# Gated attention and mLSTM layer with paged block-sparse cache for samples

A Trainium2 kernel in raw Bass, and a series of changes to it. Each change is traced through the code, then its result is given.

Each engine runs its own program inside one `nc.Block`, and semaphores alone order them. The Tensor engine calls `project` for 8 query heads, 64 body slots (four jobs of sixteen chunks) and 40 closing slots, with weights passing through eight raw slots and split into a high part by Scalar and a low part by Vector. Beside the projections, a schedule indexed by the slot number `g` serves eight batches of cached pages: Pool loads key pages into four slots and value pages into eight, Vector scores the key pages and selects blocks, Pool forms the maxima, Scalar takes exponentials and the Tensor engine accumulates the value products in `pv`. Vector first raises the counters `k_used` and `v_used` to 4 and 8, and they then rise by one per consumed page, so a load into a slot waits for its previous page. In the closing slots the cached result is merged with each sample's own token through `epi`, gated, and projected to `y`.

## The inputs

The reference program's inputs, by name, type and shape:

~~~text
x_prompt: float32 [1, 256, 1024]
x_sample: float32 [8, 1, 1024]
cache_k: float32 [1, 80, 128, 8, 128]
cache_v: float32 [1, 80, 128, 8, 128]
page_table: int32 [8, 8]
state_mlstm_C: float32 [1, 8, 4, 256, 256]
state_mlstm_n: float32 [1, 8, 4, 256]
state_mlstm_m: float32 [1, 8, 4]
norm_w: float32 [1, 1024]
w_in: float32 [1, 1024, 11272]
b_gates: float32 [1, 8]
q_norm_w: float32 [1, 128]
k_norm_w: float32 [1, 128]
mh_norm_w: float32 [1, 256]
w_proj_attn: float32 [1, 1024, 1024]
w_proj_mlstm: float32 [1, 1024, 1024]
w_out: float32 [1, 1024, 1024]
~~~

## The kernel

This version passes the check below. Parts that the changes do not touch are left out, as marked.

~~~python
from contextlib import ExitStack
import numpy as np
import concourse.bass as bass
from concourse import mybir
F32 = mybir.dt.float32
F32R = mybir.dt.float32r
I32 = mybir.dt.int32
ALU = mybir.AluOpType
ACT = mybir.ActivationFunctionType
AX = mybir.AxisListType
ds = bass.ds
P = 128
LO = 32
D = 1024
SEQ = 256
NB = 8
T = SEQ + NB
KC = D // P
HEADS = 8
HD = 128
MH = 4
MHD = 256
EC = MHD // P
PAST = 1024
PAGE = 128
PAGES = PAST // PAGE
BLOCK = 256
PPB = BLOCK // PAGE
NBLK = PAST // BLOCK
TOPK = 3
ROT = HD // 4
THETA = 500000.0
EPS = 1e-6
SCALE = HD ** -0.5
BIG = 1e30
AQ, AK, AV, AZ, MQ, MK, MV, MO, MZ, GA, GM, GATES = (D * i for i in range(12))
GROUPS = [AK, MQ, MK, MV, AV, MO, AZ, MZ]
CHUNKS = 2 * len(GROUPS)
WRAW = 8
WSPLIT = 4
AHEAD = 3
LOW = AHEAD - 1
KSLOTS = 4
VSLOTS = 8
CSLOTS = NB
JOBS = 4
BLANKS = 6
C_ID, C_ONE, C_EPS, C_PICKB, C_FIRST = 0, 128, 256, 257, 288
C_ROT, C_MASK, C_TRIT, C_COS, C_SIN, C_RANK, C_END = (
    288, 416, 800, 928, 928 + T, 928 + 2 * T, 928 + 2 * T + 32)
GW = LO + MH
VG = 4
VW = D // VG
VC = 32
BODY = JOBS * CHUNKS
LAST = BODY + 5 * KC
SUMS, SELECT, SHIFT, EXP, TOTAL, GATHER = range(6)
LAGS = (9, 10, 11, 12, 14, 20)
STARTS = [2 + 9 * b for b in range(NB - 1)]
KEYS = [[s + p for p in range(PAGES)] for s in STARTS] + [[65, 66, 68, 69, 71, 72, 74, 75]]
STEPS = [[s + lag for lag in LAGS] for s in STARTS] + [[77, 78, 79, 80, 81, 85]]
VISITS = [[s + 13 + 2 * p for p in range(PAGES // 2)] for s in STARTS] + [[82, 84]]
LOADS = [[]] + [[VISITS[b - 1][p // 2] for p in range(PAGES)] for b in range(1, NB)]
def due(g, step):
    for b in range(NB):
        if g == STEPS[b][step]:
            return b
    return None
def key_page(g):
    for b in range(NB):
        if g in KEYS[b]:
            return b * PAGES + KEYS[b].index(g)
    return None
def value_visit(g):
    for b in range(NB):
        for p, slot in enumerate(VISITS[b]):
            if g == slot:
                return b, p, PAGES // len(VISITS[b])
    return None
def value_loads(g):
    return [b * PAGES + p for b in range(1, NB) for p in range(PAGES) if g == LOADS[b][p]]
class Chain:
    def __init__(self, eng, sem):
        self.eng, self.sem, self.n = eng, sem, 0
    def link(self, ins):
        self.n += 1
        ins.then_inc(self.sem, 1)
        self.eng.wait_ge(self.sem, self.n)
    def step(self, ins):
        self.n += 1
        ins.then_inc(self.sem, 1)
    def join(self):
        self.eng.wait_ge(self.sem, self.n)
def build(nc, a, o):
    ctx = ExitStack()
    with ctx:
        def sb(name, shape, dt=F32):
            return ctx.enter_context(nc.sbuf_tensor(name, shape, dt))
        def sem(name):
            return ctx.enter_context(nc.semaphore(name))
# ... lines 101 to 181 left out
        pj = [ctx.enter_context(nc.psum_tensor(f"pj{i}", [P, 512], F32)) for i in range(2)]
        wk = [ctx.enter_context(nc.psum_tensor(f"wk{i}", [P, 512], F32)) for i in range(4)]
        pa = [ctx.enter_context(nc.psum_tensor(f"pa{i}", [P, 512], F32)) for i in range(2)]
# ... lines 185 to 210 left out
        yout = xsq
        wins = pairs[:, :, NBLK - 1:, :]
        lost = pairs[:, :, :, :].rearrange("p k n h -> p (k n h)")[:, (NBLK - 2) * HEADS:(NBLK - 2) * HEADS + (NBLK - 1) * (2 * NBLK - 2) * HEADS]\
            .rearrange("p (k n h) -> p k n h", k=NBLK - 1, h=HEADS)[:, :, 0:NBLK, :]
        whole = gpad[:, :, :]
        others = bass.AP(whole.tensor, whole.offset + HEADS, [whole.ap[0], [HEADS, NBLK - 1], [HEADS, NBLK], [1, HEADS]])
        boot, boot_c, boot_r, boot_n, boot_g = sem("boot"), sem("boot_c"), sem("boot_r"), sem("boot_n"), sem("boot_g")
        boot_x = [sem(f"boot_x{i}") for i in range(4)]
        blank, blank_eye = sem("blank"), sem("blank_eye")
        xsq_act, xsq_dve, xn_ready = sem("xsq_act"), sem("xsq_dve"), sem("xn_ready")
        n_ps, n_ready = sem("n_ps"), sem("n_ready")
        row_put, row_load, q_put = sem("row_put"), sem("row_load"), sem("q_put")
        q_row = [sem(f"q_row{i}") for i in range(2)]
        q_spread, row_spread = sem("q_spread"), sem("row_spread")
        wload = [sem(f"wload{i}") for i in range(WRAW)]
        whi_ready, wlo_ready = sem("whi_ready"), sem("wlo_ready")
        kload = [sem(f"kload{i}") for i in range(KSLOTS)]
        vload = [sem(f"vload{i}") for i in range(VSLOTS)]
        cload = [sem(f"cload{i}") for i in range(CSLOTS // 2)]
# ... lines 230 to 253 left out
        q_dram = nc.dram_tensor("q_dram", (NB, D), F32, kind="Internal").ap()
        rows_dram = nc.dram_tensor("rows_dram", (MH, 2 * SEQ), F32, kind="Internal").ap()
        block = ctx.enter_context(nc.Block())
        @block.sync
        def _(sp):
            def load_w(n):
                if n >= WRAW:
                    sp.wait_ge(proj, n - WRAW + 1)
                sp.dma_start(wraw[:, n % WRAW].rearrange("p k c -> p (k c)"), a["weights"][n]).then_inc(wload[n % WRAW], 16)
            def load_states(j, h):
                if j:
                    sp.wait_ge(cstore[h], 16 * j)
                sp.dma_start(cslot[:, 2 * h:2 * h + 2].rearrange("p b c e -> p (b c e)"),
                             a["states"][j, :, 2 * h * EC * MHD:2 * (h + 1) * EC * MHD]).then_inc(cload[h], 16)
# ... lines 268 to 308 left out
        def _(pool):
            for odd in range(2):
                pool.memset(prob[:, odd, PAGES * HEADS:], 0.0).then_inc(blank, 1)
            pool.memset(qmask[:, :, :], 0.0).then_inc(blank, 1)
            pool.memset(mvs2[:, :].bitcast(F32), 0.0).then_inc(blank, 1)
            pool.memset(eye2[:, :].bitcast(F32), 0.0).then_inc(blank_eye, 1)
            pool.dma_start(ptab[:, :], a["page_table"].rearrange("(o b) n -> o (b n)", o=1)).then_inc(table_load, 16)
# ... lines 316 to 318 left out
            for row in (0, LO):
                pool.tensor_copy(eye2[row:row + NB, :], ident[row:row + NB, row:row + NB]).then_inc(blank, 1)
            def page(cache, tile, s, used):
                phys = pool.value_load(ptab[0:1, ds(s, 1)], min_val=0, max_val=cache.shape[1] - 1)
                pool.wait_ge(used, s + 1)
                src = cache[0, ds(phys, 1)].rearrange("o t h d -> t (o h d)")
                return pool.dma_start(tile, src)
            def keys(s):
                page(a["cache_k"], kpages[:, s % KSLOTS, :], s, k_used).then_inc(kload[s % KSLOTS], 16)
            def values(s):
                page(a["cache_v"], vpages[:, s % VSLOTS, :], s, v_used).then_inc(vload[s % VSLOTS], 16)
            def queries(b):
                if b >= 2:
                    pool.wait_ge(k_used, KSLOTS + PAGES * (b - 1))
                pool.dma_start(qbc[0:1, b % 2, :], q_dram[b:b + 1, :]).then_inc(q_row[b % 2], 16)
            def spread_queries(b):
                pool.wait_ge(q_row[b % 2], 16 * ((b + 1) // 2))
                nc.gpsimd.partition_broadcast(qbc[:, b % 2, :], qbc[0:1, b % 2, :]).then_inc(q_spread, 1)
            def decay_rows(j):
                if j:
                    pool.wait_ge(n_ps, j)
                    pool.wait_ge(va_ready, j)
                    pool.wait_ge(h_ready, j)
                pool.dma_start(wt[0:1, 0:SEQ], rows_dram[j:j + 1, 0:SEQ]).then_inc(row_load, 16)
                pool.dma_start(emt[0:1, :], rows_dram[j:j + 1, SEQ:2 * SEQ]).then_inc(row_load, 16)
            def spread_rows(j):
                pool.wait_ge(row_load, 32 * (j + 1))
                nc.gpsimd.partition_broadcast(wt[:, 0:SEQ], wt[0:1, 0:SEQ]).then_inc(row_spread, 1)
                nc.gpsimd.partition_broadcast(emt, emt[0:1, :]).then_inc(row_spread, 1)
            pool.wait_ge(proj, 2)
            for s in range(KSLOTS):
                keys(s)
            for s in range(VSLOTS - 1):
                values(s)
            pool.wait_ge(rows_ready, 1)
            pool.dma_start(rows_dram, rows[:, :, :].rearrange("p a t -> p (a t)")).then_inc(row_put, 16)
            pool.wait_ge(row_put, 16)
            decay_rows(0)
            spread_rows(0)
            pool.wait_ge(qs_ready, 2)
            pool.dma_start(q_dram, qs[:, :]).then_inc(q_put, 16)
            nc.gpsimd.partition_broadcast(qbc[:, 0, :], qs[0:1, :]).then_inc(q_spread, 1)
            pool.wait_ge(q_put, 16)
            queries(1)
            pool.wait_ge(q_spread, 1)
            values(VSLOTS - 1)
            for g in range(LAST):
# ... lines 366 to 368 left out
                    nc.gpsimd.partition_all_reduce(gmax[:, b, :], mx[:, b % 2, :], P, bass.bass_isa.ReduceOp.max).then_inc(gmax_ready, 1)
                s = key_page(g)
                if s is not None:
                    if s + KSLOTS < NB * PAGES:
                        keys(s + KSLOTS)
                    if s % PAGES == 0 and 2 <= s // PAGES + 1 < NB:
                        queries(s // PAGES + 1)
                    if s % PAGES == 2 and s // PAGES + 1 < NB:
                        spread_queries(s // PAGES + 1)
                for s in value_loads(g):
                    values(s)
                if g % CHUNKS == 13 and g // CHUNKS + 1 < JOBS:
                    decay_rows(g // CHUNKS + 1)
                if g % CHUNKS == 14 and g // CHUNKS + 1 < JOBS:
                    spread_rows(g // CHUNKS + 1)
        @block.tensor
        def _(pe):
            mm = nc.tensor.matmul
            def tr(out, in_, rows_):
                return nc.tensor.transpose(out, in_, ident[0:rows_, 0:rows_])
            pe.wait_ge(blank, 3)
            for _ in range(BLANKS):
                mm(wk[3][:, 0:NB * VC], qmask[:, 0, 0:P], qmask[:, 0, :], start=True, stop=True)
# ... lines 392 to 400 left out
            last.then_inc(gate_ps, 1)
            def project(bank, n, src, parts=None):
                pe.wait_ge(whi_ready, n + 1)
                q = n % WSPLIT
                if src is mrg2 and parts:
                    pe.wait_ge(wlo_ready, n + 1)
                    for k in range(KC):
                        pe.wait_ge(parts, k + 1)
                        mm(bank[:, 0:T], whi[:, q, k, :], src[:, 0, k, :], start=(k == 0), stop=False)
                        mm(bank[:, 0:T], wlo[:, n % WRAW, k, :], src[:, 0, k, :], start=False, stop=False)
                        last = mm(bank[:, 0:T], whi[:, q, k, :], src[:, 1, k, :], start=False, stop=(k == KC - 1))
                    last.then_inc(proj, 1)
                    return
                if parts:
                    for k in range(KC):
                        pe.wait_ge(xhi_ready, k // 2 + 1)
                        mm(bank[:, 0:T], whi[:, q, k, :], src[:, 0, k, :], start=(k == 0), stop=False)
                    pe.wait_ge(wlo_ready, n + 1)
                    for k in range(KC):
                        mm(bank[:, 0:T], wlo[:, n % WRAW, k, :], src[:, 0, k, :], start=False, stop=False)
                    for k in range(KC):
                        pe.wait_ge(parts, k + 1)
                        last = mm(bank[:, 0:T], whi[:, q, k, :], src[:, 1, k, :], start=False, stop=(k == KC - 1))
                    last.then_inc(proj, 1)
                    return
                for k in range(KC):
                    for g in range(2):
                        mm(bank[:, 0:T], whi[:, q, k, :], src[:, g, k, :], start=(k == 0 and g == 0), stop=False)
                pe.wait_ge(wlo_ready, n + 1)
                for k in range(KC):
                    last = mm(bank[:, 0:T], wlo[:, n % WRAW, k, :], src[:, 0, k, :], start=False, stop=(k == KC - 1))
                last.then_inc(proj, 1)
            def norm_sums(ss, ro, i, src):
                mm(ss[:, 0:T], ones, sq[:, i, :], start=True, stop=True)
                mm(ro[:, 0:T], rot, src, start=True, stop=True).then_inc(norm_ps, 1)
            for h in range(HEADS + 1):
                if h < HEADS:
                    if h >= 2:
                        pe.wait_ge(evac, h - 1)
                    project(pj[h % 2], h, xn2, parts=xlo_ready if h == 0 else None)
                if h >= 1:
                    g = h - 1
                    pe.wait_ge(evac, g + 1)
                    if g == 0:
                        pe.wait_ge(boot_r, 16)
                    if g >= 2:
                        pe.wait_ge(q_ready, g - 1)
                    norm_sums(wk[2 * (g % 2)], wk[2 * (g % 2) + 1], g % 2, qT[:, g, :])
            def query_rows(bank, first):
                for h in range(first, first + 4):
                    last = tr(bank[0:NB, (h - first) * P:(h - first + 1) * P], qT[:, h, SEQ:T], P)
                last.then_inc(qs_ps, 1)
            def keys_side(j, i):
                if i in (1, 3):
                    n = i // 2
                    pe.wait_ge(evac, HEADS + j * CHUNKS + n + 1)
                    if n == 0:
                        pe.wait_ge(c_ready, NB * j - 2) if j else pe.wait_ge(q_ready, HEADS)
                        pe.wait_ge(attg_ready, 2 * j)
                    else:
                        pe.wait_ge(c_ready, NB * j) if j else pe.wait_ge(qs_ready, 2)
                        pe.wait_ge(mrs_ready, j + 1)
                    norm_sums(wk[2 * n], wk[2 * n + 1], n, kT[:, n, :])
                if i in (4, 6):
                    n = i // 2 - 2
                    pe.wait_ge(kT_ready, 2 * j + n + 1)
                    mm(wk[n][:, 0:P], qT[:, 2 * j + n, 0:P], kT[:, n, 0:P], start=True, stop=True)
                    mm(wk[n][:, P:384], qT[:, 2 * j + n, P:SEQ], kT[:, n, 0:SEQ], start=True, stop=True).then_inc(sc_ps, 1)
                if i in (8, 10):
                    n = i // 2 - 4
# ... lines 471 to 476 left out
                if i == 10:
                    pe.wait_ge(evac, HEADS + j * CHUNKS + 10)
                    pe.wait_ge(mv_ready, 2 * j + 1)
                    for t in range(2):
# ... lines 481 to 492 left out
            def states_side(j, i):
                if i == 6:
                    pe.wait_ge(evac, HEADS + j * CHUNKS + 6)
                    pe.wait_ge(kT_ready, 2 * j + 2)
                    for t in range(2):
# ... lines 498 to 536 left out
                if i == 10:
# ... lines 538 to 542 left out
                    mm(wk[3][:, 0:SEQ], ones, sw[:, 0:SEQ], start=True, stop=False)
                    mm(wk[3][:, P:SEQ], ones, sw[:, SEQ:384], start=False, stop=True).then_inc(den_ps, 1)
                    for e in range(EC):
                        mm(wk[1][:, e * SEQ:(e + 1) * SEQ], mv_nat[:, 0, e * P:(e + 1) * P], sw[:, 0:SEQ], start=True, stop=False)
# ... lines 547 to 576 left out
                    for e in range(EC):
                        last = mm(wk[3][:, 0:T], ones, sq[:, e, :], start=(e == 0), stop=(e == 1))
                    last.then_inc(mln_ps, 1)
            def cache_side(g):
                b = due(g, SUMS)
                if b is not None:
                    pe.wait_ge(k_used, KSLOTS + PAGES * (b + 1))
                    pe.wait_ge(g_read, b)
                    mm(page_sums[b % 2], ones, sco[:, b % 2].rearrange("p a h -> p (a h)"), start=True, stop=True).then_inc(g_ps, 1)
                visit = value_visit(g)
                if visit is not None:
                    b, p, many = visit
                    if p == 0:
                        pe.wait_ge(prob_ready, b + 1)
                        pe.wait_ge(accr_ready, b)
                    for pg in range(many * p, many * (p + 1)):
                        s = b * PAGES + pg
                        pe.wait_ge(vload[s % VSLOTS], 16 * (s // VSLOTS + 1))
                        for q in range(VG):
                            first = pg * HEADS + q * (HEADS // VG)
                            last = mm(pv[q * VC:(q + 1) * VC, 0:VW], prob[:, b % 2, first:first + VC],
                                      vpages[:, s % VSLOTS, q * VW:(q + 1) * VW], start=(pg == 0), stop=(pg == PAGES - 1))
                        last.then_inc(v_used, 1)
            def beside(g):
                if g == 0:
                    pe.wait_ge(q_ready, HEADS)
                    query_rows(pa[1], 0)
                    query_rows(wk[2], 4)
                    pe.wait_ge(rows_ready, 1)
                    for t in range(2):
                        tr(pa[0][:, t * MH:(t + 1) * MH], gr[:, 2, t * P:(t + 1) * P], MH)
# ... lines 608 to 616 left out
            for g in range(BODY):
                pe.wait_ge(evac, HEADS + g - 1)
                project(pj[g % 2], HEADS + g, xn2)
                if g < 2:
# ... lines 621 to 625 left out
            def sample_tokens():
                pe.wait_ge(ep_dve, 1)
                mm(wk[0][:, 0:64], ones, epi[:, 0, :], start=True, stop=True).then_inc(ep_ps, 1)
            def sample_totals():
                pe.wait_ge(l_read, NB)
                pe.wait_ge(ep_dve, 3)
                mm(wk[0][:, 0:64], ones, lsum[:, :, :].rearrange("p b h -> p (b h)"), start=True, stop=True).then_inc(l_ps, 1)
            def sample_values():
                pe.wait_ge(acc_put, 32 * NB)
                pe.wait_ge(mrs_ready, JOBS + 1)
                tr(wk[3][:, 0:64], arow[:, :], HEADS * NB).then_inc(acc_ps, 1)
            for i in range(5 * KC):
                m, c = i // KC, i % KC
                if i < 2:
                    pe.wait_ge(evac, HEADS + BODY - 1 + i)
                elif i == 2:
                    pe.wait_ge(attg_ready, 2 * JOBS)
                elif i == 3:
                    pe.wait_ge(c_ready, NB * JOBS)
                else:
                    b = i - 4
                    pe.wait_ge(*((sg_ready, b + 1) if b < 2 * KC else (ywk, b - 2 * KC + 1) if b < 4 * KC else (ep_y, b - 4 * KC + 1)))
                if c == 0 and m == 2:
                    pe.wait_ge(a2_lo, 2)
                if c == 0 and m == 3:
                    pe.wait_ge(a2_lo, 5)
                project(banks[i % 4], HEADS + BODY + i, (xn2, xn2, mlg2, att2, mrg2)[m], parts=mrg_lo if i == 4 * KC else None)
                if i == 3:
                    sample_tokens()
                if i == 20:
                    sample_totals()
                cache_side(BODY + i)
                if i == 22:
                    sample_values()
        @block.scalar
        def _(act):
            A = nc.scalar.activation
            ch = Chain(act, act_step)
            act.sem_inc(mrs_ready, 1)
# ... lines 665 to 668 left out
            for half in range(2):
                act.wait_ge(boot_x[2 * half], 16)
                part = slice(4 * half, 4 * half + 2)
                A(xsq[:, part], xT[:, part], ACT.Square).then_inc(xsq_act, 1)
            act.wait_ge(boot_c, 16)
            act.wait_ge(xss_ps, 1)
            ch.link(A(rs[:, 0, :], wk[0][:, 0:T], ACT.Ln, scale=1.0 / D, bias=epsc))
            A(rs[:, 0, :], rs[:, 0, :], ACT.Exp, scale=-0.5).then_inc(xrs, 1)
            def split_hi(n):
                act.wait_ge(wload[n % WRAW], 16 * (n // WRAW + 1))
                if n >= WSPLIT:
                    act.wait_ge(proj, n + 1 - WSPLIT)
                A(whi[:, n % WSPLIT], wraw[:, n % WRAW], ACT.Copy).then_inc(whi_ready, 1)
            split_hi(0)
# ... lines 683 to 690 left out
            def head_copy(n, dst, w, i):
                act.wait_ge(proj, n + 1)
                A(dst, pj[n % 2][:, 0:T], ACT.Copy, scale=w)
                A(sq[:, i, :], pj[n % 2][:, 0:T], ACT.Square).then_inc(evac, 1)
            def inv_rms(ss, dst, width):
                ch.link(A(dst, ss, ACT.Ln, scale=1.0 / width, bias=epsc))
                return A(dst, dst, ACT.Exp, scale=-0.5)
# ... lines 698 to 716 left out
            def fade_states(j, pair):
                act.wait_ge(qc_ps, j + 1)
                for b in (2 * pair, 2 * pair + 1):
                    A(cslot[:, b], cslot[:, b], ACT.Copy, scale=bcg[:, 0, j, b:b + 1]).then_inc(fade_ready, 1)
            def store_states(j, h):
                act.wait_ge(c_ready, NB * j + 2 * h + 2)
                act.dma_start(o["C_s"][j, :, 2 * h * EC * MHD:2 * (h + 1) * EC * MHD],
                              cslot[:, 2 * h:2 * h + 2].rearrange("p b c e -> p (b c e)")).then_inc(cstore[h], 16)
            def cache_probs(b):
                act.wait_ge(pm_ready, b + 1)
                A(probs[:, b % 2], probs[:, b % 2], ACT.Exp, scale=SCALE).then_inc(prob_ready, 1)
            def gather(b):
                act.wait_ge(v_used, VSLOTS + PAGES * (b + 1))
                act.wait_ge(acc_put, 32 * b)
                A(accr[:, :], pv[:, 0:VW], ACT.Copy).then_inc(accr_ready, 1)
            def put_rows(b):
                act.wait_ge(accr_ready, b + 1)
                for odd in range(2):
                    act.dma_start(arow[ds(NB * odd + b, VG, step=2 * NB), :], accr[ds(odd, VG, step=VC), odd * HD:(odd + 1) * HD]).then_inc(acc_put, 16)
            def output_gate(j):
                act.wait_ge(evac, HEADS + (j + 1) * CHUNKS)
                A(zraw[:, 1], zraw[:, 1], ACT.Silu).then_inc(sig_ready, 1)
                act.wait_ge(mln_ps, j + 1)
                act.wait_ge(mlg_ready, j)
                inv_rms(wk[3][:, 0:T], mrs[:, :], MHD).then_inc(mrs_ready, 1)
# ... lines 742 to 850 left out
            for i in range(5 * KC):
# ... lines 852 to 874 left out
                if i == 5:
                    act.wait_ge(ep_dve, 1)
                    act.dma_start(o["k_s"], kTs[:, :, :].rearrange("p h b -> p (h b)")).then_inc(st_misc, 16)
                    act.dma_start(o["v_s"], vTs[:, :, :].rearrange("p h b -> p (h b)")).then_inc(st_misc, 16)
                    act.wait_ge(nso_ready, JOBS)
                    act.dma_start(o["n_s"], nT[:, :, :, :].rearrange("p j c b -> p (j c b)")).then_inc(st_ns, 16)
                    act.wait_ge(n_ready, JOBS)
                    act.dma_start(o["n_p"], nnew[ds(0, VG, step=VC), :, :].rearrange("p j c -> p (j c)")).then_inc(st_n, 16)
                    act.wait_ge(st_k, 16 * JOBS)
                if i == 19:
                    act.wait_ge(ep_dve, 3)
                    A(epi[:, 4:6, :], epi[:, 4:6, :], ACT.Exp, scale=SCALE).then_inc(ep_act, 1)
                if i in (16, 17):
                    act.wait_ge(proj, HEADS + BODY + 2 * KC)
                    part = slice(0, 4) if i == 16 else slice(4, 8)
                    A(att2[:, 0, part, 0:SEQ], qT[:, part, 0:SEQ], ACT.Copy).then_inc(a2_hi, 1)
                if m < 2:
                    act.wait_ge(proj, n + 1)
                    A((sga, sgm)[m][:, c, :], banks[i % 4][:, 0:T], ACT.Sigmoid).then_inc(sg_ready, 1)
                elif m == 3:
# ... lines 895 to 897 left out
        def _(dve):
            V = nc.vector
            ch = Chain(dve, dve_step)
            def split_lo(n):
                dve.wait_ge(whi_ready, n + 1)
                V.tensor_tensor(wlo[:, n % WRAW], wraw[:, n % WRAW], whi[:, n % WSPLIT], ALU.subtract).then_inc(wlo_ready, 1)
            dve.sem_inc(v_used, VSLOTS)
            for half in range(2):
                dve.wait_ge(boot_x[2 * half + 1], 16)
                part = slice(4 * half + 2, 4 * half + 4)
                ch.link(V.tensor_tensor(xsq[:, part], xT[:, part], xT[:, part], ALU.mult))
                dve.wait_ge(xsq_act, half + 1)
                V.tensor_tensor(xsq[:, part], xsq[:, part], xsq[:, 4 * half:4 * half + 2], ALU.add).then_inc(xsq_dve, 1)
            dve.wait_ge(boot, 16)
            dve.wait_ge(xrs, 1)
            dve.sem_inc(k_used, KSLOTS)
            def x_lo(p):
                dve.wait_ge(xhi_ready, p + 1)
                V.tensor_tensor(xn2[:, 1, 2 * p:2 * p + 2, :], xT[:, 2 * p:2 * p + 2, :], xn2[:, 0, 2 * p:2 * p + 2, :],
                                ALU.subtract).then_inc(xlo_ready, 2)
# ... lines 918 to 922 left out
            for p in range(KC // 2):
                x_lo(p)
            dve.wait_ge(blank, 6)
            ch.step(V.memset(gpad[:, NBLK:, :], 3.0e38))
            ch.step(V.memset(pairs[:, :, 0:NBLK - 1, :], 0.0))
            dve.wait_ge(gate_raw, 2)
            V.scalar_tensor_tensor(out=gr[:, 3, :], in0=gr[:, 1, :], scalar=-1.0, in1=gr[:, 1, :], op0=ALU.mult, op1=ALU.min).then_inc(gate_e, 1)
            for n in range(1, AHEAD):
                split_lo(n)
            def rope_norm(x, r, ro, done):
                ch.step(V.tensor_tensor(hT[:, 0, :], ro[:, 0:T], sin, ALU.mult))
                ch.link(V.tensor_tensor(x, x, cos, ALU.mult))
                ch.link(V.tensor_tensor(x, x, hT[:, 0, :], ALU.add))
                V.tensor_tensor(x, x, r, ALU.mult).then_inc(done, 1)
            for h in range(HEADS):
                if h + AHEAD < HEADS + LOW:
                    split_lo(h + AHEAD)
                if h == 1:
                    dve.wait_ge(gate_ln, 1)
                    ch.link(V.tensor_scalar(gr[:, 1, :], gr[:, 1, :], 0.0, None, ALU.min))
                    ch.link(V.tensor_tensor(gr[:, 1, :], gr[:, 1, :], gr[:, 3, :], ALU.subtract))
                    ch.link(V.tensor_tensor_scan(gr[:, 3, 0:SEQ], ones[0:MH, 0:1].broadcast_to([MH, SEQ]), gr[:, 1, 0:SEQ], 0.0, ALU.mult, ALU.add))
                if h == 2:
                    ch.link(V.tensor_tensor(gr[:, 2, 0:SEQ], gr[:, 0, 0:SEQ], gr[:, 3, 0:SEQ], ALU.subtract))
                    ch.link(V.tensor_tensor_scan(gr[:, 5, 0:SEQ], ones[0:MH, 0:1].broadcast_to([MH, SEQ]), gr[:, 2, 0:SEQ], 0.0, ALU.mult, ALU.max))
                    ch.link(V.tensor_tensor(gr[:, 4, 0:SEQ], gr[:, 3, 0:SEQ], gr[:, 5, 0:SEQ], ALU.add))
                if h == 3:
                    ch.step(V.tensor_scalar(rows[:, 0, :], gr[:, 5, 0:SEQ], -1.0, None, ALU.mult))
                    ch.link(V.tensor_scalar(rows[:, 1, :], gr[:, 4, 0:SEQ], -1.0, None, ALU.mult))
                    dve.sem_inc(rows_ready, 1)
                dve.wait_ge(boot_r, 16)
                dve.wait_ge(norm_ps, h + 1)
                dve.wait_ge(rs_ready, h + 1)
                rope_norm(qT[:, h, :], rs[:, h % 2, :], wk[2 * (h % 2) + 1], q_ready)
                dve.wait_ge(q_ready, h + 1)
            ch.step(V.tensor_copy(qTs[:, :, :], qT[:, :, SEQ:T]))
            def opening(g):
                if g == 0:
                    dve.wait_ge(row_put, 16)
                    for half in range(2):
                        dve.wait_ge(qs_ps, half + 1)
                        V.tensor_copy(qs[:, half * 512:(half + 1) * 512], (pa[1], wk[2])[half][0:NB, :]).then_inc(qs_ready, 1)
                    dve.wait_ge(gtr_ps, 1)
                    ch.step(V.tensor_copy(uT[:, :, :], pa[0][:, 0:2 * MH]))
                    ch.link(V.tensor_copy(gN[:, 0:2, :], pa[0][0:NB, 2 * MH:4 * MH]))
                    dve.wait_ge(boot_n, 32)
                    ch.link(V.tensor_tensor(gN[:, 2, :], gN[:, 1, :], mstate[:, :], ALU.add))
                    ch.link(V.tensor_tensor(msnew[:, :], gN[:, 2, :], gN[:, 0, :], ALU.max))
                    ch.step(V.tensor_tensor(gN[:, 3, :], gN[:, 2, :], msnew[:, :], ALU.subtract))
                    ch.step(V.tensor_tensor(gN[:, 4, :], gN[:, 0, :], msnew[:, :], ALU.subtract))
                    V.tensor_scalar(gN[:, 5, :], msnew[:, :], -1.0, None, ALU.mult).then_inc(wN_in, 1)
                if g == 2:
                    dve.wait_ge(wN_ready, 1)
                    V.tensor_tensor(gexp[:, :, :], wN[:, :, :].rearrange("p g h -> p (g h)").unsqueeze(2).broadcast_to([NB, 12, NB]),
                                    ident[0:NB, 0:NB].unsqueeze(1).broadcast_to([NB, 12, NB]), ALU.mult).then_inc(gexp_ready, 1)
                if g == 6:
                    dve.wait_ge(bcg_ps, 1)
                    ch.link(V.tensor_copy(bcg[:, :, :, :], pa[0][:, 64:160]))
                    dve.sem_inc(boot_done, 1)
            def score_page(s):
                b, pg = s // PAGES, s % PAGES
                if pg == 0:
                    dve.wait_ge(q_spread, b + 1)
                dve.wait_ge(kload[s % KSLOTS], 16 * (s // KSLOTS + 1))
                for h in range(HEADS):
                    k = kpages[:, s % KSLOTS, h * HD:(h + 1) * HD]
                    last = V.tensor_tensor_reduce(k, k, qbc[:, b % 2, h * HD:(h + 1) * HD], 1.0, 0.0, ALU.mult, ALU.add,
                                                  sco[:, b % 2, pg, h:h + 1])
                last.then_inc(k_used, 1)
            def select(b):
                odd = b % 2
                g4 = gpad[:, 0:NBLK]
                dve.wait_ge(g_ps, b + 1)
                V.tensor_reduce(g4, page_sums[odd].rearrange("p (n q h) -> p n h q", n=NBLK, q=PPB), AX.X, ALU.add).then_inc(g_read, 1)
                dve.wait_ge(g_read, b + 1)
                ch.link(V.tensor_tensor(wins, g4.unsqueeze(1).broadcast_to([P, NBLK - 1, NBLK, HEADS]), others, ALU.is_ge))
# ... lines 999 to 1004 left out
            def cache_side(g):
                b = due(g, SELECT)
                if b is not None:
                    select(b)
                b = due(g, SHIFT)
                if b is not None:
                    dve.wait_ge(gmax_ready, b + 1)
                    if b >= 2:
                        dve.wait_ge(l_read, b - 1)
                        dve.wait_ge(v_used, VSLOTS + PAGES * (b - 1))
                    V.tensor_tensor(probs[:, b % 2], sco[:, b % 2],
                                    gmax[:, b, :].unsqueeze(1).broadcast_to([P, PAGES, HEADS]), ALU.subtract).then_inc(pm_ready, 1)
                b = due(g, TOTAL)
                if b is not None:
                    dve.wait_ge(prob_ready, b + 1)
                    V.tensor_reduce(lsum[:, b, :], probs[:, b % 2].rearrange("p a h -> p h a"), AX.X, ALU.add).then_inc(l_read, 1)
# ... lines 1021 to 1051 left out
            def new_states(j, bs):
                for b in bs:
                    dve.wait_ge(fade_ready, NB * j + b + 1)
                    dve.wait_ge(vbc_ps, 4 * j + b // 2 + 1)
                    row = (wk[0], wk[3], wk[0], wk[2])[b // 2][:, b % 2 * MHD:(b % 2 + 1) * MHD]
                    for d in range(EC):
                        last = V.scalar_tensor_tensor(out=cslot[:, b, d, :], in0=row, scalar=kc[:, d, b:b + 1], in1=cslot[:, b, d, :],
                                                      op0=ALU.mult, op1=ALU.add)
                    last.then_inc(c_ready, 1)
# ... lines 1061 to 1121 left out
            def round_end(j):
                new_states(j, (6, 7))
            def round_close(j):
                dve.wait_ge(sig_ready, 3 * j + 3)
                dve.wait_ge(mrs_ready, j + 2)
                dve.wait_ge(hmo_ready, j + 1)
                for e in range(EC):
                    ch.step(V.scalar_tensor_tensor(out=hT[:, e, :], in0=hT[:, e, :], scalar=mhw[:, e:e + 1], in1=mrs[:, :],
                                                   op0=ALU.mult, op1=ALU.mult))
                ch.join()
                V.tensor_tensor(mlg[:, 2 * j:2 * j + 2, :], hT[:, :, :], zraw[:, 1], ALU.mult).then_inc(mlg_ready, 1)
# ... lines 1133 to 1148 left out
            E = [epi[:, i, :].rearrange("p (h b) -> p h b", h=HEADS) for i in range(8)]
            hb = "p b h -> p h b"
            def token_scores():
                dve.wait_ge(ep_ps, 1)
                ch.link(V.tensor_copy(E[1], wk[0][:, 0:64].rearrange("p (h b) -> p h b", h=HEADS)))
                ch.link(V.tensor_tensor(E[2], E[1], gmax[:, :, :].rearrange(hb), ALU.max))
                ch.step(V.tensor_tensor(E[4], gmax[:, :, :].rearrange(hb), E[2], ALU.subtract))
                ch.link(V.tensor_tensor(E[5], E[1], E[2], ALU.subtract))
                dve.sem_inc(ep_dve, 2)
            def merged_samples():
                dve.wait_ge(ep_act, 1)
                dve.wait_ge(l_ps, 1)
                ch.link(V.tensor_tensor(E[6], wk[0][:, 0:64].rearrange("p (b h) -> p h b", b=NB), E[4], ALU.mult))
                ch.link(V.tensor_tensor(E[6], E[6], E[5], ALU.add))
                ch.step(V.tensor_tensor(E[3], vTs[:, :, :], E[5], ALU.mult))
                ch.link(V.reciprocal(E[6], E[6]))
            def merged_values():
                dve.wait_ge(acc_ps, 1)
                ch.link(V.tensor_tensor(E[7], wk[3][:, 0:64].rearrange("p (h b) -> p h b", h=HEADS), E[4], ALU.mult))
                ch.link(V.tensor_tensor(E[7], E[7], E[3], ALU.add))
                ch.link(V.tensor_tensor(E[7], E[7], E[6], ALU.mult))
                ch.link(V.tensor_tensor(qT[:, :, SEQ:T], qT[:, :, SEQ:T], E[7], ALU.mult))
                ch.link(V.tensor_copy(att2[:, 0, :, SEQ:T], qT[:, :, SEQ:T]))
                V.tensor_tensor(att2[:, 1, :, SEQ:T], qT[:, :, SEQ:T], att2[:, 0, :, SEQ:T], ALU.subtract).then_inc(a2_lo, 1)
            banks = [pj[0], pj[1], wk[1], wk[2]]
            for i in range(5 * KC + 1):
# ... lines 1175 to 1183 left out
                if i == 1:
                    round_close(JOBS - 1)
                if i == 2:
                    V.tensor_tensor(E[0], qTs[:, :, :], kTs[:, :, :], ALU.mult).then_inc(ep_dve, 1)
                cache_side(BODY + i)
                if key_page(BODY + i) is not None:
                    score_page(key_page(BODY + i))
                if i == 23:
                    merged_values()
                if i == 18:
                    token_scores()
                if i in (4, 6):
                    part = slice(0, 4) if i == 4 else slice(4, 8)
                    dve.wait_ge(a2_hi, i // 2 - 1)
                    V.tensor_tensor(mlg2[:, 1, part], mlg[:, part, :], mlg2[:, 0, part], ALU.subtract).then_inc(a2_lo, 1)
                if i in (17, 18):
                    part = slice(0, 4) if i == 17 else slice(4, 8)
                    dve.wait_ge(a2_hi, i - 14)
                    V.tensor_tensor(att2[:, 1, part, 0:SEQ], qT[:, part, 0:SEQ], att2[:, 0, part, 0:SEQ], ALU.subtract).then_inc(a2_lo, 1)
                if m == 2:
                    dve.wait_ge(proj, HEADS + BODY + i + 1)
                    dve.wait_ge(sg_ready, KC + c + 1)
                    V.tensor_tensor(sgm[:, c, :], banks[i % 4][:, 0:T], sgm[:, c, :], ALU.mult).then_inc(ywk, 1)
                elif m == 3:
                    dve.wait_ge(proj, HEADS + BODY + i + 1)
                    ch.link(V.tensor_tensor(sga[:, c, :], banks[i % 4][:, 0:T], sga[:, c, :], ALU.mult))
                    V.tensor_tensor(sgm[:, c, :], sga[:, c, :], sgm[:, c, :], ALU.add).then_inc(ywk, 1)
                if i == 21:
                    merged_samples()
                if i > 4 * KC:
                    c = i - 4 * KC - 1
                    dve.wait_ge(proj, HEADS + BODY + i)
                    if c == 0:
                        dve.wait_ge(xres_load, 16)
                    V.tensor_tensor(yout[:, c, :], banks[(i - 1) % 4][:, 0:T], xres[:, c, :], ALU.add).then_inc(ep_y, 1)
def two_sided(x):
    out = np.zeros((x.shape[0], GW), np.float32)
    out[:, 0:MH], out[:, LO:GW] = x[:, 0:MH], x[:, MH:2 * MH]
    return out
def constants():
    c = np.zeros((P, C_END), np.float32)
    c[:, C_ID:C_ID + P] = np.eye(P)
    c[:, C_ONE:C_ONE + P] = 1.0
    half = ROT // 2
    for m in range(half):
        c[m + half, C_ROT + m] = -1.0
        c[m, C_ROT + m + half] = 1.0
    r = np.arange(P)
    later = np.where(r[None, :] <= r[:, None], 0.0, -BIG)
    c[:, C_MASK:C_MASK + P] = later
    c[:, C_MASK + SEQ:C_MASK + 384] = later
    c[:, C_TRIT:C_TRIT + P] = later.T
    pos = np.concatenate([np.arange(SEQ), np.full(NB, PAST)]).astype(np.float32)
    inv = (THETA ** (-(np.arange(half, dtype=np.float64) * 2.0) / ROT)).astype(np.float32)
    ang = (inv[:, None] * pos[None, :]).astype(np.float64)
    c[:, C_COS:C_COS + T] = 1.0
    for s in range(2):
        c[s * half:(s + 1) * half, C_COS:C_COS + T] = np.cos(ang)
        c[s * half:(s + 1) * half, C_SIN:C_SIN + T] = np.sin(ang)
    c[:, C_RANK:C_RANK + 32] = 2 * BIG * (TOPK - 0.5 - np.repeat(np.arange(NBLK)[::-1], HEADS))[None, :]
    c[:, C_EPS] = EPS
    for b in range(NB):
        c[VC * (b % VG) + b // VG, C_PICKB + b] = 1.0
    return c
_INS = ["cache_k", "cache_v", "page_table", "state_mlstm_m"]
_OUTS = [("y", (P, KC * T)), ("k_p", (JOBS, P, 2, SEQ)), ("v_p", (JOBS, P, 2 * 256)),
         ("C_p", (MH, P, EC * MHD)), ("n_p", (VG, MH * MHD // VG)), ("m_p", (MH, 1)),
         ("k_s", (P, HEADS * NB)), ("v_s", (P, HEADS * NB)),
         ("C_s", (MH, P, NB * EC * MHD)), ("n_s", (P, MH * EC * NB)), ("m_s", (1, NB, MH))]
def weight_chunks(w_in, w_proj_mlstm, w_proj_attn, w_out):
    cuts = [w_in[:, AQ + 256 * n:AQ + 256 * (n + 1)] for n in range(4)]
    cuts += [w_in[:, g + 256 * j:g + 256 * (j + 1)] for j in range(JOBS) for g in GROUPS]
    for w in (w_in[:, GA:GA + D], w_in[:, GM:GM + D], w_proj_mlstm, w_proj_attn, w_out):
        cuts += [w[:, 256 * n:256 * (n + 1)] for n in range(4)]
    return np.concatenate([c.reshape(KC, P, 2, P).transpose(2, 1, 0, 3).reshape(2, P, KC * P) for c in cuts])
def kernel(**inputs):
# ... lines 1260 to 1263 left out
    for name in _INS:
        x = np.ascontiguousarray(inputs[name])
        arrays[f"in_{name}"] = x
        a[name] = nc.dram_tensor(f"in_{name}", x.shape, mybir.dt.from_np(x.dtype), kind="ExternalInput").ap()
    def cols(name):
        return np.ascontiguousarray(inputs[name]).reshape(-1, P).T
    w_in = np.ascontiguousarray(inputs["w_in"])[0]
    C = np.ascontiguousarray(inputs["state_mlstm_C"])[0].reshape(NB, MH, EC, P, MHD)
# ... lines 1272 to 1282 left out
    for name, x in laid_out.items():
        x = np.ascontiguousarray(x)
        arrays[f"in_{name}"] = x
        a[name] = nc.dram_tensor(f"in_{name}", x.shape, F32, kind="ExternalInput").ap()
    for name, shape in _OUTS:
        o[name] = nc.dram_tensor(f"out_{name}", shape, F32, kind="ExternalOutput").ap()
# ... lines 1289 to 1303 left out
~~~

## The check

Each version is built for the chip and then run in the instruction-level simulator with its race detector on. The run must end, and the outputs must be finite and agree with the reference within bounds. A version can fail by a data race (a PSUM bank conflict among them), a semaphore race, a deadlock, NaN or inf, wrong values, a read of memory that it has not written, or a refusal by the build. The simulator fills memory that was never written with NaN and refuses most reads of bytes that still belong to an earlier tile.

## Change 1, to the kernel above

This one passes the check and is taken as given; a later change starts from it.

~~~diff
--- before.py
+++ after.py
@@ -29,6 +29,7 @@
 NBLK = PAST // BLOCK
 TOPK = 3
 ROT = HD // 4
+SWAP = [(m + ROT // 2) % ROT for m in range(ROT)]
 THETA = 500000.0
 EPS = 1e-6
 SCALE = HD ** -0.5
@@ -217,6 +218,7 @@
         boot, boot_c, boot_r, boot_n, boot_g = sem("boot"), sem("boot_c"), sem("boot_r"), sem("boot_n"), sem("boot_g")
         boot_x = [sem(f"boot_x{i}") for i in range(4)]
         blank, blank_eye = sem("blank"), sem("blank_eye")
+        scaled = sem("scaled")
         xsq_act, xsq_dve, xn_ready = sem("xsq_act"), sem("xsq_dve"), sem("xn_ready")
         n_ps, n_ready = sem("n_ps"), sem("n_ready")
         row_put, row_load, q_put = sem("row_put"), sem("row_load"), sem("q_put")
@@ -345,15 +347,24 @@
                 pool.wait_ge(row_load, 32 * (j + 1))
                 nc.gpsimd.partition_broadcast(wt[:, 0:SEQ], wt[0:1, 0:SEQ]).then_inc(row_spread, 1)
                 nc.gpsimd.partition_broadcast(emt, emt[0:1, :]).then_inc(row_spread, 1)
-            pool.wait_ge(proj, 2)
-            for s in range(KSLOTS):
-                keys(s)
-            for s in range(VSLOTS - 1):
-                values(s)
-            pool.wait_ge(rows_ready, 1)
-            pool.dma_start(rows_dram, rows[:, :, :].rearrange("p a t -> p (a t)")).then_inc(row_put, 16)
-            pool.wait_ge(row_put, 16)
-            decay_rows(0)
+            pool.wait_ge(boot_r, 16)
+            for h in range(HEADS):
+                pool.wait_ge(evac, h + 1)
+                if h:
+                    pool.wait_ge(q_ready, h)
+                pool.tensor_tensor(hT[0:ROT, 1, :], qT[0:ROT, h, :], cos[0:ROT], ALU.mult).then_inc(scaled, 1)
+                if h in (1, 2):
+                    for s in range(KSLOTS // 2):
+                        keys(KSLOTS // 2 * (h - 1) + s)
+                if h in (3, 4, 5, 6):
+                    for s in range(2 * (h - 3), min(2 * (h - 2), VSLOTS - 1)):
+                        values(s)
+                if h == 5:
+                    pool.wait_ge(rows_ready, 1)
+                    pool.dma_start(rows_dram, rows[:, :, :].rearrange("p a t -> p (a t)")).then_inc(row_put, 16)
+                if h == 6:
+                    pool.wait_ge(row_put, 16)
+                    decay_rows(0)
             spread_rows(0)
             pool.wait_ge(qs_ready, 2)
             pool.dma_start(q_dram, qs[:, :]).then_inc(q_put, 16)
@@ -441,11 +452,9 @@
                 if h >= 1:
                     g = h - 1
                     pe.wait_ge(evac, g + 1)
-                    if g == 0:
-                        pe.wait_ge(boot_r, 16)
                     if g >= 2:
-                        pe.wait_ge(q_ready, g - 1)
-                    norm_sums(wk[2 * (g % 2)], wk[2 * (g % 2) + 1], g % 2, qT[:, g, :])
+                        pe.wait_ge(rs_ready, g - 1)
+                    mm(wk[2 * (g % 2)][:, 0:T], ones, sq[:, g % 2, :], start=True, stop=True).then_inc(norm_ps, 1)
             def query_rows(bank, first):
                 for h in range(first, first + 4):
                     last = tr(bank[0:NB, (h - first) * P:(h - first + 1) * P], qT[:, h, SEQ:T], P)
@@ -934,6 +943,15 @@
                 ch.link(V.tensor_tensor(x, x, cos, ALU.mult))
                 ch.link(V.tensor_tensor(x, x, hT[:, 0, :], ALU.add))
                 V.tensor_tensor(x, x, r, ALU.mult).then_inc(done, 1)
+            def rope_head(h):
+                x = qT[:, h, :]
+                ch.link(V.stream_shuffle(hT[0:ROT, 0, :], x[0:ROT], SWAP))
+                ch.step(V.tensor_tensor(hT[0:ROT, 0, :], hT[0:ROT, 0, :], sin[0:ROT], ALU.mult))
+                ch.join()
+                dve.wait_ge(scaled, h + 1)
+                ch.link(V.tensor_tensor(x[0:ROT], hT[0:ROT, 0, :], hT[0:ROT, 1, :], ALU.add))
+                dve.wait_ge(rs_ready, h + 1)
+                V.tensor_tensor(x, x, rs[:, h % 2, :], ALU.mult).then_inc(q_ready, 1)
             for h in range(HEADS):
                 if h + AHEAD < HEADS + LOW:
                     split_lo(h + AHEAD)
@@ -951,9 +969,8 @@
                     ch.link(V.tensor_scalar(rows[:, 1, :], gr[:, 4, 0:SEQ], -1.0, None, ALU.mult))
                     dve.sem_inc(rows_ready, 1)
                 dve.wait_ge(boot_r, 16)
-                dve.wait_ge(norm_ps, h + 1)
-                dve.wait_ge(rs_ready, h + 1)
-                rope_norm(qT[:, h, :], rs[:, h % 2, :], wk[2 * (h % 2) + 1], q_ready)
+                dve.wait_ge(evac, h + 1)
+                rope_head(h)
                 dve.wait_ge(q_ready, h + 1)
             ch.step(V.tensor_copy(qTs[:, :, :], qT[:, :, SEQ:T]))
             def opening(g):
@@ -1226,7 +1243,7 @@
     c[:, C_ONE:C_ONE + P] = 1.0
     half = ROT // 2
     for m in range(half):
-        c[m + half, C_ROT + m] = -1.0
+        c[m + half, C_ROT + m] = 1.0
         c[m, C_ROT + m + half] = 1.0
     r = np.arange(P)
     later = np.where(r[None, :] <= r[:, None], 0.0, -BIG)
@@ -1239,7 +1256,7 @@
     c[:, C_COS:C_COS + T] = 1.0
     for s in range(2):
         c[s * half:(s + 1) * half, C_COS:C_COS + T] = np.cos(ang)
-        c[s * half:(s + 1) * half, C_SIN:C_SIN + T] = np.sin(ang)
+        c[s * half:(s + 1) * half, C_SIN:C_SIN + T] = (2 * s - 1) * np.sin(ang)
     c[:, C_RANK:C_RANK + 32] = 2 * BIG * (TOPK - 0.5 - np.repeat(np.arange(NBLK)[::-1], HEADS))[None, :]
     c[:, C_EPS] = EPS
     for b in range(NB):
~~~

## Change 2, to the kernel above

~~~diff
--- before.py
+++ after.py
@@ -54,31 +54,30 @@
 VC = 32
 BODY = JOBS * CHUNKS
 LAST = BODY + 5 * KC
+STARTS = [2 + 10 * b for b in range(NB)]
 SUMS, SELECT, SHIFT, EXP, TOTAL, GATHER = range(6)
-LAGS = (9, 10, 11, 12, 14, 20)
-STARTS = [2 + 9 * b for b in range(NB - 1)]
-KEYS = [[s + p for p in range(PAGES)] for s in STARTS] + [[65, 66, 68, 69, 71, 72, 74, 75]]
-STEPS = [[s + lag for lag in LAGS] for s in STARTS] + [[77, 78, 79, 80, 81, 85]]
-VISITS = [[s + 13 + 2 * p for p in range(PAGES // 2)] for s in STARTS] + [[82, 84]]
-LOADS = [[]] + [[VISITS[b - 1][p // 2] for p in range(PAGES)] for b in range(1, NB)]
+LAGS = [(9, 10, 11, 12, 14, 20)] * (NB - 1) + [(8, 9, 10, 10, 11, 13)]
+VISITS = [(13, 17)] * (NB - 2) + [(13, 14), (11, 12)]
+VISIT = PAGES // 2
+LOADS = [[14 + p for p in range(PAGES)]] * (NB - 2) + [[14 + p // 2 for p in range(PAGES)]]
 def due(g, step):
     for b in range(NB):
-        if g == STEPS[b][step]:
+        if g == STARTS[b] + LAGS[b][step]:
             return b
     return None
 def key_page(g):
     for b in range(NB):
-        if g in KEYS[b]:
-            return b * PAGES + KEYS[b].index(g)
+        if STARTS[b] <= g < STARTS[b] + PAGES:
+            return b * PAGES + g - STARTS[b]
     return None
 def value_visit(g):
     for b in range(NB):
-        for p, slot in enumerate(VISITS[b]):
-            if g == slot:
-                return b, p, PAGES // len(VISITS[b])
+        for p, lag in enumerate(VISITS[b]):
+            if g == STARTS[b] + lag:
+                return b, p
     return None
 def value_loads(g):
-    return [b * PAGES + p for b in range(1, NB) for p in range(PAGES) if g == LOADS[b][p]]
+    return [(b + 1) * PAGES + p for b in range(NB - 1) for p in range(PAGES) if g == STARTS[b] + LOADS[b][p]]
 class Chain:
     def __init__(self, eng, sem):
         self.eng, self.sem, self.n = eng, sem, 0
@@ -585,11 +584,11 @@
                     mm(page_sums[b % 2], ones, sco[:, b % 2].rearrange("p a h -> p (a h)"), start=True, stop=True).then_inc(g_ps, 1)
                 visit = value_visit(g)
                 if visit is not None:
-                    b, p, many = visit
-                    if p == 0:
+                    b = visit[0]
+                    if visit[1] == 0:
                         pe.wait_ge(prob_ready, b + 1)
                         pe.wait_ge(accr_ready, b)
-                    for pg in range(many * p, many * (p + 1)):
+                    for pg in range(VISIT * visit[1], VISIT * (visit[1] + 1)):
                         s = b * PAGES + pg
                         pe.wait_ge(vload[s % VSLOTS], 16 * (s // VSLOTS + 1))
                         for q in range(VG):
~~~

The change respaces the cache schedule to ten slots per batch, with shorter lags for the last batch, two four-page value visits per batch, and its own load slots. Two things are to be checked: whether each `values` load into `vpages` finds its `v_used` count reachable without a wait cycle, and whether the last batch's `gmax` and `lsum` are complete before `token_scores` and `sample_totals` read them.

`values(s)` waits for `v_used` at `s + 1`. The counter starts at 8, so page p of batch b+1 needs page p of batch b consumed. For batches 0 to 5, visits at lags 13 and 17 consume pages 0–3 and 4–7, while Pool loads page p at lag 14+p: pages 0–3 at 14–17, pages 4–7 at 18–21. For batch 6 the visits are at 13 and 14 and the loads at 14–15 and 16–17. Each load therefore waits on a visit in a lower slot. The next batch's visits start at lag 23, or 21 for the last, above every load of its pages. These waits between loads and visits run from higher slots to lower ones, so they form no circle.

The last batch starts at 72. Its SHIFT falls in slot 82, which is `BODY + 18`; there `cache_side` waits for `gmax_ready` 8, and it stands before `token_scores` in the same iteration. Its TOTAL falls in slot 83, i = 19, and raises `l_read` to 8. `sample_totals` at i = 20 waits for `l_read` at `NB`. Both buffers are complete when read.

Verdict: it passes the check.

Result: the version passed the check.

## Change 3, on top of change 2

~~~diff
--- before.py
+++ after.py
@@ -880,7 +880,7 @@
                     act.wait_ge(n_ready, JOBS)
                     act.dma_start(o["n_p"], nnew[ds(0, VG, step=VC), :, :].rearrange("p j c -> p (j c)")).then_inc(st_n, 16)
                     act.wait_ge(st_k, 16 * JOBS)
-                if i == 19:
+                if i == 14:
                     act.wait_ge(ep_dve, 3)
                     A(epi[:, 4:6, :], epi[:, 4:6, :], ACT.Exp, scale=SCALE).then_inc(ep_act, 1)
                 if i in (16, 17):
@@ -1189,7 +1189,7 @@
                     score_page(key_page(BODY + i))
                 if i == 23:
                     merged_values()
-                if i == 18:
+                if i == 12:
                     token_scores()
                 if i in (4, 6):
                     part = slice(0, 4) if i == 4 else slice(4, 8)
~~~

The change moves `token_scores` on the Vector engine from `i == 18` to `i == 12`, and the Scalar engine's exponential of `epi[:, 4:6, :]` from `i == 19` to `i == 14`. Two things are to be checked: whether the exponential's wait on `ep_dve` is met without a wait cycle, and whether every batch's part of `gmax` is written and waited for before `token_scores` reads it.

`ep_dve` gets 1 from the `E[0]` product at i = 2 and 2 more from `dve.sem_inc(ep_dve, 2)` at the end of `token_scores`, now at i = 12. Scalar's `act.wait_ge(ep_dve, 3)` at i = 14 thus waits on an earlier Vector iteration. `token_scores` itself waits on another engine only for `ep_ps`, raised by `sample_tokens` at i = 3. That place holds no circle.

`token_scores` reads all of `gmax[:, :, :]`, eight batches, when it forms `E[2]`. Vector's wait on `gmax_ready` stands in the SHIFT step, which for batch 6 is slot 62+11 = 73 (count 7) and for batch 7 is slot 72+10 = 82 (count 8). Iteration i = 12 is slot 76. Batch 7's keys occupy slots 72 to 79, so only five of its eight pages are scored; its SUMS in slot 80 waits for `k_used` 68, and `select(7)` sits at slot 81, later in Vector's own program. Batch 7's maxima cannot exist yet, so `gmax[:, 7, :]` is read before Pool's `partition_all_reduce` fills it.

Verdict: it reads memory that it has not written, or goes out of bounds.

Result: the version read memory that it had not written, or went out of bounds.

~~~text
RuntimeError: Attempt to read data for sbuf tensor gmax (id: 55) accessed memory that's partially uninitialized
~~~

## Change 4, on top of change 1

~~~diff
--- before.py
+++ after.py
@@ -347,6 +347,7 @@
                 pool.wait_ge(row_load, 32 * (j + 1))
                 nc.gpsimd.partition_broadcast(wt[:, 0:SEQ], wt[0:1, 0:SEQ]).then_inc(row_spread, 1)
                 nc.gpsimd.partition_broadcast(emt, emt[0:1, :]).then_inc(row_spread, 1)
+            pool.wait_ge(blank, 6)
             pool.wait_ge(boot_r, 16)
             for h in range(HEADS):
                 pool.wait_ge(evac, h + 1)
@@ -1243,7 +1244,7 @@
     c[:, C_ONE:C_ONE + P] = 1.0
     half = ROT // 2
     for m in range(half):
-        c[m + half, C_ROT + m] = 1.0
+        c[m + half, C_ROT + m] = -1.0
         c[m, C_ROT + m + half] = 1.0
     r = np.arange(P)
     later = np.where(r[None, :] <= r[:, None], 0.0, -BIG)
@@ -1256,7 +1257,7 @@
     c[:, C_COS:C_COS + T] = 1.0
     for s in range(2):
         c[s * half:(s + 1) * half, C_COS:C_COS + T] = np.cos(ang)
-        c[s * half:(s + 1) * half, C_SIN:C_SIN + T] = (2 * s - 1) * np.sin(ang)
+        c[s * half:(s + 1) * half, C_SIN:C_SIN + T] = np.sin(ang)
     c[:, C_RANK:C_RANK + 32] = 2 * BIG * (TOPK - 0.5 - np.repeat(np.arange(NBLK)[::-1], HEADS))[None, :]
     c[:, C_EPS] = EPS
     for b in range(NB):
~~~

The change adds a Pool wait for `blank` to reach 6 before the query-head loop, puts -1.0 into one half of `C_ROT`, and fills `C_SIN` with unsigned sines. Two things are to be checked: whether the increments of `blank` reach 6 without depending on later Pool work, and whether `rope_head` and `rope_norm` both apply the rotation's minus sign exactly once.

Pool raises `blank` twice for the `prob` memsets, once each for `qmask` and `mvs2`, and twice for the copies into `eye2` at rows 0 and `LO`. These six instructions stand at the head of Pool's program, ahead of `pool.wait_ge(blank, 6)`, and none needs the query-head loop. The wait is reached with all its increments already issued, so it clears.

`rope_norm` reads the `rot` matmul. With -1.0 at row m+16, column m, that product is -x[m+16] for m below 16 and x[m-16] above, and unsigned `sin` then gives the right rotation for keys. `rope_head` does not use `rot`: `stream_shuffle` with `SWAP` moves rows without changing a sign, `sin[0:ROT]` now holds +sin in all 32 rows, and the two products are joined by `ALU.add`. Rows 0 to 15 become x[m]cos + x[m+16]sin where the rotation needs a minus.

The keys carry one minus and the queries none. Every query at a nonzero position is therefore wrongly turned, the attention scores of prompt and samples change, and `y` leaves the reference while the keys stay right.

Verdict: it gives wrong values.

Result: the version gave wrong values.

~~~text
output 0 (1, 256, 1024): relative error 3.370e-02 (under 2e-2 is asked for); farthest at (0, 155, 402): -23.16983413696289 for -24.991260528564453
output 1 (8, 1, 1024): relative error 1.080e-01 (under 2e-2 is asked for); farthest at (2, 0, 910): 9.926346778869629 for 6.4620890617370605
output 2 (1, 1, 256, 8, 128): relative error 4.477e-07 (under 2e-2 is asked for); farthest at (0, 0, 200, 1, 44): -19.263423919677734 for -19.26345443725586
output 3 (1, 1, 256, 8, 128): relative error 4.414e-07 (under 2e-2 is asked for); farthest at (0, 0, 90, 4, 119): -3.497065305709839 for -3.4970617294311523
output 4 (1, 1, 4, 256, 256): relative error 2.514e-06 (under 2e-2 is asked for); farthest at (0, 0, 2, 234, 216): -0.38937175273895264 for -0.38937485218048096
[cut]
~~~

## Change 5, on top of change 2

~~~diff
--- before.py
+++ after.py
@@ -54,30 +54,20 @@
 VC = 32
 BODY = JOBS * CHUNKS
 LAST = BODY + 5 * KC
-STARTS = [2 + 10 * b for b in range(NB)]
-SUMS, SELECT, SHIFT, EXP, TOTAL, GATHER = range(6)
-LAGS = [(9, 10, 11, 12, 14, 20)] * (NB - 1) + [(8, 9, 10, 10, 11, 13)]
-VISITS = [(13, 17)] * (NB - 2) + [(13, 14), (11, 12)]
-VISIT = PAGES // 2
-LOADS = [[14 + p for p in range(PAGES)]] * (NB - 2) + [[14 + p // 2 for p in range(PAGES)]]
-def due(g, step):
-    for b in range(NB):
-        if g == STARTS[b] + LAGS[b][step]:
-            return b
+START, PERIOD = 2, 9
+SUMS, SELECT, SHIFT, EXP, VALUES, TOTAL, GATHER = 9, 10, 11, 12, 13, 14, 20
+def due(g, lag):
+    b, left = divmod(g - START - lag, PERIOD)
+    return b if left == 0 and 0 <= b < NB else None
+def key_page(g):
+    b, pg = divmod(g - START, PERIOD)
+    return b * PAGES + pg if 0 <= b < NB and pg < PAGES else None
+def value_pair(g):
+    for p in range(PAGES // 2):
+        b = due(g, VALUES + 2 * p)
+        if b is not None:
+            return b, p
     return None
-def key_page(g):
-    for b in range(NB):
-        if STARTS[b] <= g < STARTS[b] + PAGES:
-            return b * PAGES + g - STARTS[b]
-    return None
-def value_visit(g):
-    for b in range(NB):
-        for p, lag in enumerate(VISITS[b]):
-            if g == STARTS[b] + lag:
-                return b, p
-    return None
-def value_loads(g):
-    return [(b + 1) * PAGES + p for b in range(NB - 1) for p in range(PAGES) if g == STARTS[b] + LOADS[b][p]]
 class Chain:
     def __init__(self, eng, sem):
         self.eng, self.sem, self.n = eng, sem, 0
@@ -374,8 +364,11 @@
                         queries(s // PAGES + 1)
                     if s % PAGES == 2 and s // PAGES + 1 < NB:
                         spread_queries(s // PAGES + 1)
-                for s in value_loads(g):
-                    values(s)
+                pair = value_pair(g)
+                if pair is not None:
+                    for s in range(pair[0] * PAGES + 2 * pair[1] + VSLOTS, pair[0] * PAGES + 2 * pair[1] + VSLOTS + 2):
+                        if s < NB * PAGES:
+                            values(s)
                 if g % CHUNKS == 13 and g // CHUNKS + 1 < JOBS:
                     decay_rows(g // CHUNKS + 1)
                 if g % CHUNKS == 14 and g // CHUNKS + 1 < JOBS:
@@ -582,13 +575,13 @@
                     pe.wait_ge(k_used, KSLOTS + PAGES * (b + 1))
                     pe.wait_ge(g_read, b)
                     mm(page_sums[b % 2], ones, sco[:, b % 2].rearrange("p a h -> p (a h)"), start=True, stop=True).then_inc(g_ps, 1)
-                visit = value_visit(g)
-                if visit is not None:
-                    b = visit[0]
-                    if visit[1] == 0:
+                pair = value_pair(g)
+                if pair is not None:
+                    b = pair[0]
+                    if pair[1] == 0:
                         pe.wait_ge(prob_ready, b + 1)
                         pe.wait_ge(accr_ready, b)
-                    for pg in range(VISIT * visit[1], VISIT * (visit[1] + 1)):
+                    for pg in (2 * pair[1], 2 * pair[1] + 1):
                         s = b * PAGES + pg
                         pe.wait_ge(vload[s % VSLOTS], 16 * (s // VSLOTS + 1))
                         for q in range(VG):
@@ -651,7 +644,7 @@
                 project(banks[i % 4], HEADS + BODY + i, (xn2, xn2, mlg2, att2, mrg2)[m], parts=mrg_lo if i == 4 * KC else None)
                 if i == 3:
                     sample_tokens()
-                if i == 20:
+                if i == 18:
                     sample_totals()
                 cache_side(BODY + i)
                 if i == 22:
@@ -880,7 +873,7 @@
                     act.wait_ge(n_ready, JOBS)
                     act.dma_start(o["n_p"], nnew[ds(0, VG, step=VC), :, :].rearrange("p j c -> p (j c)")).then_inc(st_n, 16)
                     act.wait_ge(st_k, 16 * JOBS)
-                if i == 19:
+                if i == 14:
                     act.wait_ge(ep_dve, 3)
                     A(epi[:, 4:6, :], epi[:, 4:6, :], ACT.Exp, scale=SCALE).then_inc(ep_act, 1)
                 if i in (16, 17):
@@ -1189,7 +1182,7 @@
                     score_page(key_page(BODY + i))
                 if i == 23:
                     merged_values()
-                if i == 18:
+                if i == 12:
                     token_scores()
                 if i in (4, 6):
                     part = slice(0, 4) if i == 4 else slice(4, 8)
~~~

The change replaces the schedule tables with a nine-slot period and fixed lags, visits value pages in pairs, and moves `token_scores`, the `epi` exponential and `sample_totals` to earlier slots. Two things are to be checked: whether every batch's `gmax` is written and waited for before `token_scores` at `i == 12`, and whether `value_pair` loads and consumes each `vpages` slot once, in `v_used` order.

Batch 7 starts at 2 + 9·7 = 65. Its keys take slots 65 to 72, SUMS 74, SELECT 75 and SHIFT 76. Iteration i = 12 is slot 76, and there `cache_side(BODY + i)` stands before `token_scores`; its SHIFT waits for `gmax_ready` 8. All eight parts of `gmax` are written and waited for. Scalar's exponential at i = 14 follows the `ep_dve` 3 that Vector reaches at i = 12, and TOTAL at slot 79, i = 15, brings `l_read` to 8 before `sample_totals` at i = 18.

`value_pair` matches g - 15 = 9b + 2p with p from 0 to 3. Since 2p is at most 6, below 9, each slot names at most one pair, and the pairs come in page order. The Tensor engine consumes pages 8b+2p and 8b+2p+1 there; Pool loads the pages eight higher, whose waits on `v_used` are met once those two are consumed. The visit needs pages loaded nine slots earlier (for batch 0, in Pool's opening), EXP at lag 12, and the previous gather, at lag 11 of this batch, so it never waits on Pool's loads of its own slot. Eight opening loads and 56 here give 64, each once.

Verdict: it passes the check.

Result: the version passed the check.
